# A change to a kernel

A Trainium2 kernel in raw Bass. Each change is traced through the code before it is run; then its result is given, and at the end why.

## The inputs

From the reference program:

~~~python
D_MODEL = 1024
BATCH = 1
SEQ = 512
DEPTH = 2
N_A_LAYERS = DEPTH // 2
N_B_LAYERS = DEPTH - N_A_LAYERS
HEAD_DIM = 128
GDN_HEADS = 6
GDN_WIDTH = GDN_HEADS * HEAD_DIM
CONV_WIDTH = 4
CHUNK = 64
FOX_HEADS = 6
FOX_WIDTH = FOX_HEADS * HEAD_DIM
Q_BLOCK = 128
MEM_LEN = 256
MEM_HEADS = 4
MEM_HEAD_DIM = 64
MEM_WIDTH = MEM_HEADS * MEM_HEAD_DIM
MIX_WIDTH = GDN_WIDTH + MEM_WIDTH
A_IN_WIDTH = 4 * GDN_WIDTH + 2 * GDN_HEADS + MEM_WIDTH
B_IN_WIDTH = FOX_WIDTH + MEM_WIDTH
KV_WIDTH = 2 * FOX_WIDTH + FOX_HEADS
FFN_HIDDEN = 2816
EPS = 1e-6
NEG_INF = -1e30
kernel_name = "yoco_gdn_fox_macaron_memory"
~~~

The reference program's inputs, by name, type and shape:

~~~text
x: float32 [1, 512, 1024]
mem: float32 [1, 256, 1024]
ffn1_norm: float32 [2, 1024]
ffn1_w_gate_up: float32 [2, 1024, 5632]
ffn1_w_down: float32 [2, 2816, 1024]
mix_norm: float32 [2, 1024]
ffn2_norm: float32 [2, 1024]
ffn2_w_gate_up: float32 [2, 1024, 5632]
ffn2_w_down: float32 [2, 2816, 1024]
gdn_w_in: float32 [1, 1024, 3340]
gdn_conv: float32 [1, 4, 2304]
gdn_A_log: float32 [1, 6]
gdn_dt_bias: float32 [1, 6]
gdn_out_norm: float32 [1, 128]
fox_w_in: float32 [1, 1024, 1024]
w_out: float32 [2, 1024, 1024]
mem_norm: float32 [1024]
mem_w_kv: float32 [2, 1024, 512]
kv_norm: float32 [1024]
kv_w: float32 [1024, 1542]
kv_b_f: float32 [6]
final_norm: float32 [1024]
~~~

## The kernel

This version passes the check below. Parts that the changes do not touch are left out, as marked.

~~~python
import math
from contextlib import ExitStack
import concourse.bass as bass
from concourse import mybir
F32 = mybir.dt.float32
F32R = mybir.dt.float32r
ALU = mybir.AluOpType
ACT = mybir.ActivationFunctionType
AX_X = mybir.AxisListType.X
P = 128
D_MODEL = 1024
SEQ = 512
# ... lines 13 to 25 left out
KT = D_MODEL // P
# ... lines 27 to 39 left out
MEM_AFTER = (4, 5, 6, 7)
MEM_VALUES_AFTER = 8
HEAD_UNITS = 10
BLOCK = 32
# ... lines 44 to 49 left out
K_UNITS, Q_UNITS, V_UNITS, QM_UNIT, Z_UNITS = (1, 2, 3), (4, 5, 6), (7, 8, 9), 10, (11, 12, 13)
# ... lines 51 to 70 left out
PAIRS = KT // 2
BLOCK_W = PAIRS * P
DIRECT_W = 3 * BLOCK_W
T4, T2, T3 = 0, 1, 2
S1, S2, S4, S3 = 0, 1, 2, 3
DONE = 5
# ... lines 77 to 79 left out
LATE_T = 1
# ... lines 81 to 84 left out
def unit_plan(phases):
    first_unit, first_group, sizes = {}, {}, []
# ... lines 87 to 89 left out
        first_unit[name], first_group[name] = len(sizes), group
# ... lines 91 to 112 left out
def build_trunk(nc, mem, x, ffn1_norm, ffn1_gu, ffn1_down, mix_norm, ffn2_norm, ffn2_gu, ffn2_down,
# ... lines 114 to 116 left out
    first_unit, first_group, unit_words = unit_plan(phases)
# ... lines 118 to 129 left out
    fed_by = {"up0": "xtr0", "gdnin0": "down0", "up1": "wout0", "kv0": "down1", "up2": "kv0",
              "foxin0": "down2", "up3": "wout1"}
    with ExitStack() as ctx:
# ... lines 133 to 258 left out
        core = Region(x_at, X_BYTES)
# ... lines 260 to 346 left out
        raw_in = [sem(f"raw_in{s}") for s in range(2)]
# ... lines 348 to 367 left out
        pool_sum, dve_sum = sem("pool_sum"), sem("dve_sum")
        direct_hi, direct_lo, sums_hi, sums_lo = (sem(n) for n in (
            "direct_hi", "direct_lo", "sums_hi", "sums_lo"))
        product_done, part_taken, gate_step, half_scaled = (sem(n) for n in (
# ... lines 372 to 424 left out
        def slot(u0):
            return u0 % 2
        feeds = {feeder: name for name, feeder in fed_by.items()}
        def seven_index(name):
            return SEVEN.index(name)
        def units_before(name):
            return NP * seven_index(name) - HEAD_UNITS
        def sums_made(name):
            return units_before(name) + seven_index(name) - 1
        def whole_first(name):
            return fed_by[name] in second_half
        def pair_step(feeder, kk, step):
            done = LATE_T
# ... lines 438 to 455 left out
        def weights_landed(u0, i=0):
            return 32 * (u0 // 2 + 1) + 32 * i
        block = ctx.enter_context(nc.Block())
        @block.sync
        def _(sp):
            def load(u0, parts, i=0, summed=None):
# ... lines 462 to 465 left out
                for dst, src in parts:
                    sp.dma_start(dst, src).then_inc(raw_in[slot(u0)], 16)
# ... lines 468 to 480 left out
            for name in phases:
                kind, idx = name[:-1], int(name[-1])
                u = first_unit[name]
                if kind == "xtr":
# ... lines 485 to 497 left out
                    for gu in (0, 1):
                        sp.dma_start(first_w[:, half:, gu, :],
                                     ffn_gu[0][:, half:, gu * FFN:gu * FFN + P]).then_inc(raw_in[0], 16)
# ... lines 501 to 604 left out
        def _(pe):
# ... lines 606 to 671 left out
            def operands(name):
                def of(kk):
                    even, odd, lo_cols, hi_cols = 2 * kk, 2 * kk + 1, slice(0, TOK), slice(TOK, SEQ)
                    if name == "B11":
                        return x_hi[:, even, lo_cols], x_lo[:, even, lo_cols]
                    if name == "T1":
                        return x_hi[:, even, hi_cols], x_lo[:, even, hi_cols]
                    if name == "B21":
                        return x_hi[:, odd, lo_cols], x_lo[:, odd, lo_cols]
                    if name == "B22":
                        return x_hi[:, odd, hi_cols], x_lo[:, odd, hi_cols]
                    t = {"T4": T4, "T2": T2, "T3": T3}[name]
                    return t_x[:, t, 0, kk, :], t_x[:, t, 1, kk, :]
                return of
# ... lines 686 to 690 left out
            def direct_at(u, q):
                return lambda kk: (slot(u), (3 * kk + q) * P)
            def sum_at(u, r):
                return lambda kk: (slot(u + 1), r * BLOCK_W + kk * P)
            def seven_regions(g0):
                b = bank_of(g0)
                lo_cols, hi_cols = slice(0, TOK), slice(TOK, SEQ)
# ... lines 698 to 700 left out
            def seven_product(dst, weights, x_of):
                for kk in range(PAIRS):
                    last = seven_part(dst, weights, x_of, kk, first=True, last=True)
                return last
            def whole_unit(name, u, g):
                x, b, s = seven_index(name), bank_of(g), slot(u)
                late = second_half[fed_by[name]]
                pe.wait_ge(lo_ready, u + 1)
                bank_free(g)
                for kk in range(PAIRS):
                    pe.wait_ge(pair_ready, pair_step(fed_by[name], kk, 3))
                    for c in (2 * kk, 2 * kk + 1) if kk else (1, 0):
                        for o in range(2):
# ... lines 714 to 723 left out
                            if c == KT - 1 and o == 0:
                                last.then_inc(product_done, DONE - 2)
                        if c in (4, 5):
                            last.then_inc(product_done, 1)
                last.then_inc(unit_done, 1)
            def seven_first(name, u, g):
                x = seven_index(name)
                to = seven_regions(g)
                early_sum = lambda kk: (slot(u), DIRECT_W + kk * P)
                last_pair = PAIRS - 1
                def part(product, weights, operand, kk, first=False, last=False):
                    return seven_part(to[product], weights, operands(operand), kk, first=first, last=last)
                pe.wait_ge(direct_lo, units_before(name) + 1)
                bank_free(g)
                for kk in range(last_pair):
                    pe.wait_ge(pair_ready, pair_step(fed_by[name], kk, 2))
                    pe.wait_ge(t_ready, PAIRS * x + kk + 1)
                    part(2, direct_at(u, 2), "B21", kk, first=True)
                    part(1, direct_at(u, 0), "B11", kk, first=True)
                    if kk == 0:
                        pe.wait_ge(sums_lo, sums_made(name) + 1)
                    part(5, early_sum, "T1", kk, first=True)
                    done = part(4, direct_at(u, 1), "T4", kk)
                done.then_inc(product_done, 1)
                pe.wait_ge(sums_lo, sums_made(name) + 2)
# ... lines 749 to 755 left out
                pe.wait_ge(pair_ready, pair_step(fed_by[name], last_pair, 2))
                part(2, direct_at(u, 2), "B21", last_pair)
                part(1, direct_at(u, 0), "B11", last_pair)
                part(5, early_sum, "T1", last_pair)
                pe.wait_ge(t_ready, PAIRS * x + last_pair + 1)
                part(4, direct_at(u, 1), "T4", last_pair, last=True).then_inc(product_done, 1)
                part(3, sum_at(u, S4), "B22", last_pair, last=True).then_inc(product_done, 1)
                part(6, sum_at(u, S2), "T2", last_pair, last=True).then_inc(product_done, 2)
                part(7, sum_at(u, S3), "T3", last_pair, last=True).then_inc(unit_done, 1)
            def seven_unit(name, u, g, n, i=0, spread=False):
                x = seven_index(name)
                to = seven_regions(g + n)
                pe.wait_ge(direct_lo, units_before(name) + n + 1 + 2 * i)
# ... lines 769 to 778 stand in the diff
                seven_product(to[5], sum_at(u, S1), operands("T1")).then_inc(product_done, 1)
                seven_product(to[6], sum_at(u, S2), operands("T2")).then_inc(product_done, 1)
                pe.wait_ge(lo_ready, u + n + 1 + 2 * i)
                pe.wait_ge(part_taken, units_before(name) + n + 1 + 2 * i)
                seven_product(to[3], sum_at(u, S4), operands("B22")).then_inc(product_done, 1)
                seven_product(to[7], sum_at(u, S3), operands("T3")).then_inc(unit_done, 1)
# ... lines 785 to 828 left out
            for name in phases:
                kind, idx = name[:-1], int(name[-1])
                u, g = first_unit[name], first_group[name]
# ... lines 832 to 855 left out
                elif name == "up0":
# ... lines 857 to 864 left out
                    for n in range(HEAD_UNITS):
                        nu = first_up_unit(n)
                        if n == 0:
                            unit(u, g, x_hi, x_lo, feed=KT * feeds_before[fed_by[name]], turn=turn_x)
# ... lines 869 to 916 left out
                elif kind == "up":
                    if whole_first(name):
# ... lines 919 to 921 left out
                    seven_unit(name, u, g, 1, spread=whole_first(name))
# ... lines 923 to 925 left out
                elif name == LAST_DOWN:
# ... lines 927 to 942 left out
                    for x in range(2):
                        for n, tiles in enumerate(LAST_TILES):
# ... lines 945 to 956 left out
                            for i, tokens in enumerate(groups):
                                if x == 0 and n == 0:
                                    pe.wait_ge(evac, g - 1 + i)
                                for k_at, c in enumerate(tiles):
                                    for t in tokens:
                                        toks = slice(t * P, (t + 1) * P)
                                        cols = slice(k_at * HALF_COLS, (k_at + 1) * HALF_COLS)
# ... lines 964 to 980 left out
                elif kind == "gdnin":
                    bz, by = bank_of(g + Z_UNITS[0]), bank_of(g + QM_UNIT)
# ... lines 983 to 1200 left out
                elif name == "wout0":
                    def mix_column(n, c, first, last, outs=range(2)):
                        hi, lo = gdn_mixed(c)
                        s = slot(u + n)
                        for o in outs:
                            at = c * 2 * P + o * P
                            done = split_products(ps[:, bank_of(g + n) + o, :], w_hi[s][:, at:at + P],
                                                  w_lo[s][:, at:at + P], hi, lo, first, last)
                        if last:
                            done.then_inc(unit_done, 1)
# ... lines 1211 to 1237 left out
                elif name == "wout1":
# ... lines 1239 to 1286 left out
                    for n in (2, 3):
# ... lines 1288 to 1292 left out
                        for c in range(KT):
                            if n == 2 and c == KT // 2:
                                pe.wait_ge(lo_ready, u + n + 1)
                            for o in range(2):
                                done = column(n, c, o, first=c == 0, last=c == KT - 1)
                        done.then_inc(unit_done, 1)
                elif kind == "kv":
                    stacked_unit(u, g, KT * feeds_before[fed_by[name]])
                    for n in range(1, 1 + HEADS):
                        unit(u + n, g + n, x_hi, x_lo, release=n == HEADS,
                             beside=(lambda c: c == 0 and spread_sum(fed_by[name])) if n == 1 else None,
                             part=LEAD_PARTS[name] if n == 1 else None)
                elif kind == "foxin":
# ... lines 1306 to 1381 left out
                    unit(u, g, x_hi, x_lo, feed=KT * feeds_before[fed_by[name]])
                    spread_sum(fed_by[name])
# ... lines 1384 to 1404 left out
        def _(act):
            def round_hi_part(u, part):
                s, half = slot(u), unit_words[u] // 2
                if part == 0:
                    act.wait_ge(raw_in[s], weights_landed(u))
# ... lines 1410 to 1413 left out
            def round_hi(u, i=0):
                if not isinstance(u, int) or u < units:
                    n, s = unit_words[u], slot(u)
                    act.wait_ge(raw_in[s], weights_landed(u, i))
# ... lines 1418 to 1425 left out
            def square_free(name, c, i=0):
                done = KT * sums_before[name] + c
                if done >= 2:
                    act.wait_ge(sum_ready, done - 1 + 2 * i)
# ... lines 1430 to 1460 left out
            def even_hi(name, kk):
                act.wait_ge(t_sum_ready, 4 * (PAIRS * seven_index(feeds[name]) + kk) + 1)
                nc.scalar.activation(x_hi[:, 2 * kk, :], even_f[name][:, kk, :], ACT.Copy).then_inc(pair_hi_ready, 1)
            def t_hi(name, kk):
                act.wait_ge(t_sum_ready, 4 * (PAIRS * seven_index(feeds[name]) + kk) + 4)
                nc.scalar.activation(t_x[:, :, 0, kk, :], t_f[:, :, 1, kk, :], ACT.Copy).then_inc(t_hi_ready, 1)
            def direct_round(u, m, pairs=slice(0, PAIRS), i=0):
                return nc.scalar.activation(direct(w_hi, slot(u))[:, pairs],
                                            direct_blocks(slot(u + m))[:, pairs, 1:4, :], ACT.Copy)
# ... lines 1470 to 1475 stand in the diff
                direct_round(u, 0).then_inc(direct_hi, 1)
                act.wait_ge(pool_sum, 2 * units_before(name) + 1)
                sum_round(slot(u), S1, S2, DIRECT_W).then_inc(sums_hi, 1)
            def seven_lead_more(name, u, columns):
                act.wait_ge(dve_sum, 2 * units_before(name) + 2)
                columns()
                sum_round(slot(u + 1), S2, S3, BLOCK_W).then_inc(sums_hi, 1)
            def seven_lead_last(name, u):
                act.wait_ge(pool_sum, 2 * units_before(name) + 2)
# ... lines 1485 to 1491 left out
            for name in phases:
                kind, idx = name[:-1], int(name[-1])
                u, g = first_unit[name], first_group[name]
                gain = gain_after.get(name)
                if kind == "xtr":
                    def load_x(n):
                        cols = slice(X_COLS[n] * P, X_COLS[n + 1] * P)
# ... lines 1499 to 1512 left out
                    def round_quarter(i, signal):
                        words = slice(i * FULL_UNIT // 4, (i + 1) * FULL_UNIT // 4)
                        nc.scalar.activation(w_hi[0][:, words], raw[0][:, words], ACT.Copy).then_inc(signal, 1)
                    for c in range(KT):
# ... lines 1517 to 1524 left out
                        if c == 3:
                            act.wait_ge(raw_in[0], weights_landed(0))
# ... lines 1527 to 1538 left out
                    act.wait_ge(raw_in[1], weights_landed(1))
# ... lines 1540 to 1554 left out
                elif kind == "up":
                    before = units_before(name)
                    done = DONE * before
                    if name == "up0":
# ... lines 1559 to 1562 left out
                        for n in range(HEAD_UNITS - 1):
# ... lines 1564 to 1566 left out
                            else:
                                act.wait_ge(raw_in[slot(u + nu + 2)], weights_landed(u + nu + 2))
                                act.wait_ge(unit_done, u + nu + 1)
                                direct_round(u + nu + 2, 0).then_inc(direct_hi, 1)
# ... lines 1571 to 1591 left out
                    def take_first(n, j, i=0, closed=1):
                        act.wait_ge(product_done, done + DONE * n + closed + 2 * DONE * i)
                        nc.scalar.activation(first_taken[:, j, :], ps[:, bank_of(g + n), 0:TOK],
                                             ACT.Copy).then_inc(part_taken, 2 if n == 1 and normed else 1)
                    def silu(n, j, i=0):
                        steps = 3 if n == 0 and normed else 0
# ... lines 1598 to 1600 left out
                    def take_whole():
                        act.wait_ge(unit_done, u + 1)
                        act.wait_ge(sum_ready, KT * (sums_before[fed_by[name]] + 1))
# ... lines 1604 to 1610 left out
                    def first_sums(n, product, i=0):
                        act.wait_ge(pool_sum, 2 * (before + n) + 1 + 4 * i)
                        act.wait_ge(dve_sum, 2 * (before + n) + 1 + 4 * i)
                        if n == 1 and normed:
                            sum_round(slot(u + 1), S1, S4, 0).then_inc(sums_hi, 3)
                        else:
                            act.wait_ge(product_done, product + 2 * DONE * i)
                            sum_round(slot(u + 1), S1, S4, 0).then_inc(sums_hi, 1)
                    def split_hi(n):
                        k = tile_at(n)
                        act.wait_ge(prod_ready, NP * idx + n + 1)
                        if k == T4_TILES:
                            act.wait_ge(product_done, done + DONE * (NP - 1) + 2)
                        if k == T2_TILES:
                            act.wait_ge(product_done, done + DONE * (NP - 1) + 4)
# ... lines 1626 to 1629 left out
                        if k == TAKEN_TILES:
                            act.wait_ge(evac, g + NP)
                        nc.scalar.activation(hid_hi[:, k, :], hid[:, k, :], ACT.Copy).then_inc(hid_hi_ready, 1)
                    def next_direct(n, i=0):
# ... lines 1634 to 1640 stand in the diff
                            act.wait_ge(product_done, done + DONE * n + 2 + 2 * DONE * i)
                            direct_round(u, n + 1, i=i).then_inc(direct_hi, 1)
                    def step(n, j, i=0, split=None):
# ... lines 1644 to 1652 stand in the diff
                            silu(0, 0)
                            first_sums(3, at + 4)
                            silu(1, 1)
                            return
                        if n:
                            if n > 1:
                                silu(n - 1, 1 - j, i)
                            take_first(n, j, i)
# ... lines 1661 to 1670 stand in the diff
                        act.wait_ge(dve_sum, 2 * (before + n) + 1)
                        act.wait_ge(unit_done, u + n)
                        sum_round(slot(u + 1), S1, S4, 0).then_inc(sums_hi, 1)
                        nc.scalar.activation(x_hi[:, 0:KT:2, TOK:], even_f["xtr0"][:, :, TOK:],
# ... lines 1675 to 1679 left out
                        take_first(n, n % 2)
                        next_direct(n)
                        first_sums(n + 1, done + DONE * n + 4)
                    normed = fed_by[name] != "kv0"
# ... lines 1684 to 1704 left out
                    take_first(NP - 1, 1)
                    for n in range(FREE_TILES, FREE_TILES + PAIRS):
                        split_hi(n)
                    act.wait_ge(product_done, done + DONE * (NP - 1) + 2)
# ... lines 1709 to 1783 left out
                elif kind == "gdnin":
                    qkv = [t[:, 2 * n:2 * n + 2, :] for t in (k, q, v) for n in range(HEADS // 2)]
                    tiles = [2 * m + o for m in (*range(3, 6), *range(0, 3), *range(6, 9)) for o in range(2)]
                    by = 2 * ((g + QM_UNIT) % 2)
# ... lines 1788 to 1799 left out
                    def token_values(m):
                        act.wait_ge(v_turned, m + 1)
                        b = (4, 6, by)[m]
# ... lines 1803 to 1805 left out
                    def values_ready(m):
                        act.wait_ge(u_prod, m + 1)
                        nc.scalar.activation(two_banks(v_tok, m), ps[:, by:by + 2, :], ACT.Copy).then_inc(u_ready, 1)
                    def token_keys(m):
                        act.wait_ge(k_turned, m + 1)
                        b = (4, 6, by)[m]
# ... lines 1812 to 1816 left out
                    for n in range(11):
                        if n == 0:
                            root_mean_square(fed_by[name], rstd[:])
# ... lines 1820 to 1927 left out
                elif name == "wout0":
                    for n in range(KT // 2):
# ... lines 1930 to 1935 left out
                        act.wait_ge(evac, g + n + 1)
                        even_source(name, n)
                        odd_hi(name, n)
                        late_hi(name, n)
# ... lines 1940 to 1945 stand in the diff
                    def memory_hi(t):
                        act.wait_ge(ma_pv, MT + t + 1)
                        nc.scalar.activation(fmem_hi[:, t, :], ps[:, (b1 + 1, 4)[t], :],
                                             ACT.Copy).then_inc(mix_hi, 1)
# ... lines 1950 to 1962 left out
                    for n in range(KT // 2):
# ... lines 1964 to 1967 left out
                        act.wait_ge(evac, g + n + 1)
                        even_source(name, n)
                        odd_hi(name, n)
                        late_hi(name, n)
# ... lines 1972 to 1977 stand in the diff
                    for n in range(1 + HEADS):
                        up = u + HEADS + 1
                        if n == HEADS:
                            act.wait_ge(unit_done, up)
                            odd_hi(name, PAIRS - 1)
                            even_hi(name, PAIRS - 1)
                            seven_lead_last(feeds[name], up)
                        elif n == HEADS - 1:
                            seven_lead(feeds[name], up)
# ... lines 1987 to 1999 left out
                        if n == HEADS - 1:
# ... lines 2001 to 2004 left out
                            seven_lead_more(feeds[name], up,
                                            lambda: act.wait_ge(x_free, N_REL * releases[name] + HEADS))
                elif kind == "foxin":
                    b1 = 2 * ((g + 1) % 2)
                    root_mean_square(fed_by[name], rstd[:])
# ... lines 2010 to 2041 left out
        def _(dve):
            def cut_lo_part(u, part, hi_parts=None, part_signal=None):
# ... lines 2044 to 2048 left out
                cols = slice(part * half, (part + 1) * half)
# ... lines 2050 to 2076 left out
            def scaled(dst, g0, outs, scale, tokens=SEQ, signal=None):
                src = ps[:, bank_of(g0):bank_of(g0) + outs, 0:tokens]
                by = scale.rearrange("p (o n) -> p o n", o=1).broadcast_to([P, outs, tokens])
                nc.vector.tensor_tensor(dst, src, by, ALU.mult).then_inc(evac, 1)
            def pair_columns(name, kk):
                at = 4 * (PAIRS * seven_index(feeds[name]) + kk)
                gain = gain_after[name] + 2 * kk
                even_gain, odd_gain = gains[:, gain:gain + 1], gains[:, gain + 1:gain + 2]
                src, even, odd = even_f[name], h[:, 2 * kk, :], h[:, 2 * kk + 1, :]
                t2 = t_f[:, T2, 1, kk, :]
                def t_one():
                    dve.wait_ge(even_ready, at // 4 + 1)
                    nc.vector.scalar_tensor_tensor(src[:, kk, TOK:], even[:, TOK:], even_gain, src[:, kk, 0:TOK],
                                                   op0=ALU.mult, op1=ALU.subtract).then_inc(t_sum_ready, 1)
                def t_two():
                    dve.wait_ge(t_sum_ready, at + 1)
                    nc.vector.scalar_tensor_tensor(t2, odd[:, TOK:], odd_gain, src[:, kk, TOK:],
                                                   op0=ALU.mult, op1=ALU.subtract).then_inc(t_sum_ready, 1)
                def t_four_three():
                    dve.wait_ge(t_sum_ready, at + 2)
                    nc.vector.scalar_tensor_tensor(t_f[:, T4, 1, kk, :], odd[:, 0:TOK], odd_gain, t2,
                                                   op0=ALU.mult, op1=ALU.subtract).then_inc(t_sum_ready, 1)
                    nc.vector.tensor_tensor(t_f[:, T3, 1, kk, :], t2, src[:, kk, 0:TOK],
                                            ALU.subtract).then_inc(t_sum_ready, 1)
                def odd_lo():
                    dve.wait_ge(pair_hi_ready, pair_step(name, kk, 1))
                    nc.vector.scalar_tensor_tensor(x_lo[:, 2 * kk + 1, :], odd, odd_gain,
                                                   x_hi[:, 2 * kk + 1, :].bitcast(F32), op0=ALU.mult,
                                                   op1=ALU.subtract).then_inc(pair_ready, 1)
                def late_lo():
                    dve.wait_ge(pair_hi_ready, pair_step(name, kk, 2))
                    nc.vector.scalar_tensor_tensor(second_half[name][:, 1, kk, :], even[:, TOK:], even_gain,
                                                   second_half[name][:, 0, kk, :].bitcast(F32), op0=ALU.mult,
                                                   op1=ALU.subtract).then_inc(pair_ready, 1)
                def even_lo():
                    dve.wait_ge(pair_hi_ready, pair_step(name, kk, 3 if name in second_half else 2))
                    nc.vector.tensor_tensor(x_lo[:, 2 * kk, :], src[:, kk, :], x_hi[:, 2 * kk, :].bitcast(F32),
                                            ALU.subtract).then_inc(pair_ready, 1)
                def t_lo():
                    dve.wait_ge(t_hi_ready, at // 4 + 1)
                    nc.vector.tensor_tensor(t_x[:, :, 1, kk, :], t_f[:, :, 1, kk, :], t_x[:, :, 0, kk, :].bitcast(F32),
                                            ALU.subtract).then_inc(t_ready, 1)
                return t_one, t_two, t_four_three, odd_lo, even_lo, t_lo, late_lo
            def add_square(name, c):
                done = KT * sums_before[name] + c
                dve.wait_ge(sq_ready, done + 1)
                if c == 0:
                    dve.wait_ge(sum_zero, sums_before[name])
                else:
# ... lines 2126 to 2141 stand in the diff
                nc.vector.tensor_tensor(by_pair(sums[:, S2, :]), by_pair(sums[:, S1, :]), blocks[:, :, 1, :],
                                        ALU.subtract).then_inc(dve_sum, by)
                dve.wait_ge(dve_sum, at + 1 + 4 * i)
                nc.vector.tensor_tensor(by_pair(sums[:, S4, :]), blocks[:, :, 3, :], by_pair(sums[:, S2, :]),
                                        ALU.subtract).then_inc(dve_sum, 1)
            def direct_cut(u, m, pairs=slice(0, PAIRS)):
# ... lines 2148 to 2153 stand in the diff
                                        w_hi[s][:, cols].bitcast(F32), ALU.subtract).then_inc(signal, by)
            def seven_lead(name, u):
                dve.wait_ge(direct_hi, sums_made(name) + 1)
                direct_cut(u, 0).then_inc(direct_lo, 1)
                dve.wait_ge(sums_hi, sums_made(name) + 1)
                sum_cut(slot(u), S1, S2, DIRECT_W, sums_lo)
            def seven_lead_more(name, u):
                dve.wait_ge(sums_hi, sums_made(name) + 2)
# ... lines 2162 to 2183 left out
            for name in phases:
                kind, idx = name[:-1], int(name[-1])
                u, g = first_unit[name], first_group[name]
                gain = gain_after.get(name)
                if kind == "xtr":
# ... lines 2189 to 2191 left out
                    def cut_quarter(i, signal):
                        words = slice(i * FULL_UNIT // 4, (i + 1) * FULL_UNIT // 4)
# ... lines 2194 to 2237 left out
                elif kind == "up":
                    before = units_before(name)
                    done = DONE * before
                    normed = fed_by[name] != "kv0"
# ... lines 2242 to 2248 left out
                    if name == "up0":
# ... lines 2250 to 2257 left out
                        for n in range(HEAD_UNITS - 1):
# ... lines 2259 to 2262 left out
                            else:
                                second_sum(name, u + len(MEM_AFTER), n + 2)
                                dve.wait_ge(direct_hi, 1)
                                direct_cut(u + nu + 2, 0).then_inc(direct_lo, 1)
                            if n in MEM_AFTER:
                                t_one, t_two, t_four_three, _, _, t_lo, _ = pair_columns("xtr0", MEM_AFTER.index(n))
                                t_one()
                                t_two()
                                t_four_three()
                                t_lo()
# ... lines 2273 to 2303 left out
                    def steps_before(n):
                        return 4 * (before + n) - (1 if n == 1 and normed else 0)
                    def partial_sums(n, j, i=0):
                        b = bank_of(g + n)
                        up, gate = gate_up[:, j, 1, :], gate_up[:, j, 0, :]
                        dve.wait_ge(part_taken, before + n + 1 + 2 * i)
                        dve.wait_ge(product_done, done + DONE * n + 4 + 2 * DONE * i)
                        product_read(n, i)
                        nc.vector.tensor_tensor(two_halves(up), over_heads(first_taken[:, j, :], 2),
                                                two_halves(ps[:, b + 1, :]), ALU.add).then_inc(
                                                    gate_step, 4 if n == 1 and normed else 1)
                        dve.wait_ge(gate_step, steps_before(n) + 1 + 8 * i)
                        nc.vector.tensor_tensor(two_halves(gate), over_heads(up[:, TOK:], 2),
                                                two_halves(ps[:, b + 4, :]), ALU.add).then_inc(gate_step, 1)
                    def up_second(n, j, i=0):
                        dve.wait_ge(product_done, done + DONE * (n + 1) + 2 * DONE * i)
                        dve.wait_ge(gate_step, steps_before(n) + 2 + 8 * i)
                        nc.vector.tensor_tensor(gate_up[:, j, 1, TOK:], gate_up[:, j, 0, TOK:],
                                                ps[:, bank_of(g + n), TOK:], ALU.add).then_inc(gate_step, 1)
# ... lines 2323 to 2335 left out
                    def first_sums(n, i=0):
                        dve.wait_ge(sums_hi, sums_made(name) + n + 2 + 2 * i)
                        sum_cut(slot(u + 1), S1, S4, 0, sums_lo, by=3 if n == 1 and normed else 1)
# ... lines 2339 to 2343 left out
                    def next_direct(n, i=0):
                        if n == 0:
                            dve.wait_ge(direct_hi, sums_made(name) + 2)
                            direct_cut(u, 1, slice(0, PAIRS - 1))
# ... lines 2348 to 2361 stand in the diff
                        if n > 1 and not (n == 2 and normed):
                            gate_scale(n - 1, 1 - j, i)
# ... lines 2364 to 2370 stand in the diff
                            next_direct(0)
                        second_sum(name, u, n + 1, i)
                        if split is not None:
                            split_lo(split)
                        if n == 0:
                            dve.wait_ge(direct_hi, sums_made(name) + 3)
                            direct_cut(u, 1, slice(PAIRS - 1, PAIRS)).then_inc(direct_lo, 1)
                        else:
                            next_direct(n, i)
                        if n == 2 and normed:
                            gate_scale(1, 1)
                        if n == 1 and not normed:
# ... lines 2383 to 2386 left out
                        partial_sums(n, j, i)
                        first_sums(n + 1, i)
                        up_second(n, j, i)
                    def first_step(n):
                        plain_gates(n - 1, u + n - 1, g + n - 1)
                        first_sums(n)
# ... lines 2393 to 2397 left out
                        second_sum(name, u, n + 1)
                        next_direct(n)
                        partial_sums(n, n % 2)
                        first_sums(n + 1)
                        up_second(n, n % 2)
                    tail = NP - 1 - FREE_TILES
                    if name == "up0":
# ... lines 2405 to 2408 left out
                        with dve.Fori(0, (NP - HEAD_UNITS) // 2 - 2) as i:
                            for j in range(2):
                                step(HEAD_UNITS + 2 + j, j, i)
# ... lines 2412 to 2418 stand in the diff
                            step(n, n % 2)
                        with dve.Fori(0, (tail - 4) // 2) as i:
                            for j in range(2):
                                step(4 + j, j, i)
# ... lines 2423 to 2430 left out
                    partial_sums(NP - 1, 1)
                    for n in range(FREE_TILES + PAIRS, FREE_TILES + 2 * PAIRS - 2):
                        split_lo(n)
                    up_second(NP - 1, 1)
# ... lines 2435 to 2439 left out
                elif name == LAST_DOWN:
                    squares, norms = KT * sums_before[name], sums_before[name]
                    def half(x):
                        return slice(x * HALF_COLS, (x + 1) * HALF_COLS)
# ... lines 2444 to 2484 left out
                elif kind == "down":
                    def step(m, j, i=0):
# ... lines 2487 to 2499 left out
                        if leads:
                            cut_lo_part(u + 2 * m + 3, 0, LEAD_PARTS[feeds[name]], part_lo)
# ... lines 2502 to 2512 left out
                elif kind == "gdnin":
                    reciprocal_of_rms(fed_by[name], rstd[:])
# ... lines 2515 to 2547 left out
                    bz, by = bank_of(g + Z_UNITS[0]), bank_of(g + QM_UNIT)
# ... lines 2549 to 2585 left out
                    def keys_ready(m):
                        dve.wait_ge(w_prod, m + 1)
                        nc.vector.tensor_copy(k[:, 2 * m:2 * m + 2, :], ps[:, by:by + 2, :]).then_inc(w_ready, 1)
# ... lines 2589 to 2599 left out
                    for n in range(10):
                        dve.wait_ge(unit_done, u + n + 1)
                        b0 = bank_of(g + n)
                        if n == 0:
                            nc.vector.tensor_tensor(a_row[0:HEADS, :], ps[0:HEADS, b0, :],
                                                    rstd[0:HEADS, :], ALU.mult)
                            rows = slice(ROW_B, ROW_B + HEADS)
                            nc.vector.tensor_tensor(a_row[rows, :], ps[rows, b0, :], rstd[rows, :], ALU.mult)
                            for r0 in (0, ROW_B):
                                low_rows = slice(STACK + r0, STACK + r0 + HEADS)
# ... lines 2610 to 2664 left out
                    def odd_head(dst, m, signal):
                        dve.wait_ge(signal, m + 1)
                        b = (4, 6, by)[m] + 1
# ... lines 2668 to 2765 left out
                    def out_lo(a, b):
                        s, cols = slot(u + 15), slice(a * 2 * P, b * 2 * P)
# ... lines 2768 to 2796 left out
                elif name == "wout0":
                    for n in range(KT // 2):
# ... lines 2799 to 2808 left out
                        if n:
                            add_square(name, 2 * n - 1)
                        feed_pair(name, n)
                elif name == "wout1":
# ... lines 2813 to 2831 left out
                    for n in range(KT // 2):
# ... lines 2833 to 2843 left out
                        if n:
                            add_square(name, 2 * n - 1)
                        feed_pair(name, n)
                elif kind == "kv":
                    reciprocal_of_rms(fed_by[name], rstd[:])
                    for n in range(1 + HEADS):
                        dve.wait_ge(unit_done, u + n + 1)
                        up = u + HEADS + 1
                        if n == HEADS:
                            odd_lo, even_lo = pair_columns(name, PAIRS - 1)[3:5]
                            odd_lo()
                            even_lo()
                        if n == 0:
# ... lines 2857 to 2859 left out
                            low_rows = slice(STACK, STACK + HEADS)
# ... lines 2861 to 2878 left out
                        if 1 <= n <= PAIRS:
                            t_one, t_two, t_four_three, _, _, t_lo = pair_columns(name, n - 1)[:6]
                            t_one()
                            t_two()
                            t_four_three()
                            t_lo()
                        if n == HEADS - 1:
                            seven_lead(feeds[name], up)
                            second_sum(feeds[name], up, 0)
                            for kk in range(PAIRS - 1):
                                odd_lo, even_lo = pair_columns(name, kk)[3:5]
                                odd_lo()
                                even_lo()
                            seven_lead_more(feeds[name], up)
                        if n == HEADS:
                            seven_lead_last(up)
                elif kind == "foxin":
                    b0, b1 = bank_of(g), bank_of(g + 1)
                    reciprocal_of_rms(fed_by[name], rstd[:])
# ... lines 2898 to 2961 left out
        def _(pool):
# ... lines 2963 to 2970 left out
            def add_square(name, b, c, tokens=SEQ, i=0):
                done = KT * sums_before[name] + c
                pool.wait_ge(sq_ready, done + 1 + 2 * i)
                if done >= 1:
                    pool.wait_ge(sum_ready, done + 2 * i)
                nc.gpsimd.tensor_tensor(square_sum[:, 0:tokens], square_sum[:, 0:tokens],
                                        gate_up[:, b, 0, 0:tokens], ALU.add).then_inc(sum_ready, 1)
# ... lines 2978 to 2982 left out
            def first_sum(u, n, free, i=0, by=1):
                blocks = direct_blocks(slot(u + n))
                pool.wait_ge(raw_in[slot(u + n)], weights_landed(u + n, i))
                if free is not None:
                    pool.wait_ge(sums_lo, free + 2 * i)
                nc.gpsimd.tensor_tensor(by_pair(sums[:, S1, :]), blocks[:, :, 0, :], blocks[:, :, 2, :],
                                        ALU.add).then_inc(pool_sum, by)
# ... lines 2990 to 2995 left out
            for name in phases:
                kind, idx = name[:-1], int(name[-1])
                u = first_unit[name]
                if kind == "up":
                    before, sums_used = units_before(name), sums_made(name)
# ... lines 3001 to 3005 left out
                    def after_second(n, i=0):
                        pool.wait_ge(dve_sum, 2 * (before + n) + 2 + 4 * i)
                    def after_direct(n, i=0):
                        pool.wait_ge(direct_lo, before + n + 1 + 2 * i)
                    def step(n, j, i=0):
                        if n or fed_by[name] == "kv0":
                            first_sum(u, n + 1, sums_used + n + 2, i)
                        if n == 2:
                            product(0, 0)
                        if n > 1:
                            after_second(n + 1, i)
                            product(n - 1, 1 - j, i)
                        after_direct(n + 1, i)
                        if n == 0 and whole_first(name):
                            after_second(1)
                        third_sum(u, n + 1, i)
                    if name == "up0":
                        u = u + len(MEM_AFTER)
                        for n in range(HEAD_UNITS - 1):
                            if n == HEAD_UNITS - 2:
                                pool.wait_ge(unit_done, u + n)
# ... lines 3027 to 3051 left out
                elif kind == "down" and name != LAST_DOWN:
                    clear_sum(name)
                    with pool.Fori(0, KT // 2) as i:
                        for j in range(2):
                            add_square(name, j, j, i=i)
                elif kind == "gdnin":
                    pool.wait_ge(sum_done, sums_before[fed_by[name]])
# ... lines 3059 to 3074 left out
                    def substitute(js):
                        for j in js:
                            below, done = BLOCK - 1 - j, j + 1
                            shape = [BLOCKS * SOLVES, below, done]
                            tmp = tri_tmp[0:BLOCKS * SOLVES, 0:below * done].rearrange("k (i c) -> k i c", c=done)
                            by_row = m[:, j, j + 1:BLOCK].rearrange("k (i o) -> k i o", o=1).broadcast_to(shape)
                            row = m[:, j:j + 1, 0:done].broadcast_to(shape)
                            tri_op(nc.gpsimd.tensor_tensor(tmp, by_row, row, ALU.mult))
                            rest = m[:, j + 1:BLOCK, 0:done]
# ... lines 3084 to 3117 left out
                elif kind == "wout":
                    clear_sum(name)
                    pool.wait_ge(evac, first_group[name] + 1)
                    first_sum(u + KT // 2, 1, None, by=3)
# ... lines 3122 to 3161 left out
~~~

## The check

Each version is built for the chip and then run in the instruction-level simulator with its race detector on. The run must end, and the outputs must be finite and agree with the reference within bounds. A version can fail by a data race, a semaphore race, a deadlock, NaN or inf, wrong values, a read of memory that it has not written, or a refusal by the build. The simulator fills memory that was never written with NaN and refuses most reads of bytes that still belong to an earlier tile. The race detector takes semaphore waits and drains, with what follows from them, as order. Queue order serves between TensorE's matmuls and transposes, except in the row-tile case below; on another engine it does not order a compute instruction's write after an earlier compute instruction's read, whatever the distance. It also counts as data races, when nothing orders them, two engines on one PSUM bank and 32-partition quadrant, reads included; two matmuls from different row tiles of one tiling mode into one bank and quadrant; and two Pool instructions in which different Q7 cores both read or both write the same 16 partitions, the cores being counted from each operand's start partition. A wait on an engine's compute instruction covers its earlier compute instructions. Most reads of SBUF or PSUM bytes last written under another tensor's name are refused, padding included.

## Change 1, to the kernel above

~~~diff
--- before.py
+++ after.py
@@ -769,10 +769,13 @@
                 bank_free(g + n, i)
                 seven_product(to[1], direct_at(u, 0), operands("B11")).then_inc(product_done, 1)
                 if spread:
+                    seven_product(to[2], direct_at(u, 2), operands("B21"))
                     spread_sum(fed_by[name], bank=bank_of(g) + 5)
                     pe.wait_ge(t_ready, PAIRS * (x + 1))
-                seven_product(to[4], direct_at(u, 1), operands("T4"))
-                seven_product(to[2], direct_at(u, 2), operands("B21")).then_inc(product_done, 1)
+                    seven_product(to[4], direct_at(u, 1), operands("T4")).then_inc(product_done, 1)
+                else:
+                    seven_product(to[4], direct_at(u, 1), operands("T4"))
+                    seven_product(to[2], direct_at(u, 2), operands("B21")).then_inc(product_done, 1)
                 pe.wait_ge(sums_lo, sums_made(name) + n + 2 + 2 * i)
                 if name == "up0" and n == HEAD_UNITS:
                     pe.wait_ge(pair_ready, LATE_T)
@@ -1470,6 +1473,13 @@
             def sum_round(s, r0, r1, at):
                 return nc.scalar.activation(w_hi[s][:, at:at + (r1 - r0) * BLOCK_W], sums[:, r0:r1, :].rearrange(
                     "p r n -> p (r n)"), ACT.Copy)
+            def whole_lead(name):
+                u, done = first_unit[name], DONE * units_before(name)
+                act.wait_ge(raw_in[slot(u + 1)], weights_landed(u + 1))
+                act.wait_ge(product_done, done + 1)
+                direct_round(u, 1, slice(0, PAIRS - 1)).then_inc(direct_hi, 2)
+                act.wait_ge(product_done, done + 2)
+                direct_round(u, 1, slice(PAIRS - 1, PAIRS)).then_inc(direct_hi, 1)
             def seven_lead(name, u):
                 act.wait_ge(raw_in[slot(u)], weights_landed(u))
                 act.wait_ge(unit_done, u - 1)
@@ -1634,7 +1644,7 @@
                         act.wait_ge(raw_in[slot(u + n + 1)], weights_landed(u + n + 1, i))
                         if n == 0:
                             act.wait_ge(product_done, done + 1)
-                            direct_round(u, 1, slice(0, PAIRS - 1)).then_inc(direct_hi, 2 if normed else 1)
+                            direct_round(u, 1, slice(0, PAIRS - 1)).then_inc(direct_hi, 1)
                             act.wait_ge(product_done, done + 2)
                             direct_round(u, 1, slice(PAIRS - 1, PAIRS)).then_inc(direct_hi, 1)
                         else:
@@ -1644,9 +1654,16 @@
                         at = done + DONE * n
                         if n:
                             last_sums(n, i)
+                        if n == 0 and normed:
+                            first_sums(1, None)
+                            return
                         if n == 1 and normed:
+                            take_first(1, 1)
+                            next_direct(1)
                             root_mean_square(fed_by[name], rstd[:], bank=bank_of(g) + 5)
                             take_whole()
+                            first_sums(2, at + 4)
+                            return
                         if n == 2 and normed:
                             take_first(2, 0)
                             next_direct(2)
@@ -1661,10 +1678,10 @@
                         if split is not None:
                             split_hi(split)
                         next_direct(n, i)
-                        if n == 0 and not normed:
+                        if n == 0:
                             take_first(0, 0, closed=3)
                         first_sums(n + 1, at + 4, i)
-                        if n == 1 and not normed:
+                        if n == 1:
                             silu(0, 0)
                     def first_step(n):
                         act.wait_ge(pool_sum, 2 * (before + n) + 1)
@@ -1940,6 +1957,8 @@
                         even_hi(name, n)
                         for c in (2 * n, 2 * n + 1):
                             square(name, c % 2, c, h[:, c, :])
+                        if n == PAIRS - 1:
+                            whole_lead(feeds[name])
                         t_hi(name, n)
                 elif name == "wout1":
                     b1 = 2 * ((g + 1) % 2)
@@ -1972,6 +1991,8 @@
                         even_hi(name, n)
                         for c in (2 * n, 2 * n + 1):
                             square(name, c % 2, c, h[:, c, :])
+                        if n == PAIRS - 1:
+                            whole_lead(feeds[name])
                         t_hi(name, n)
                 elif kind == "kv":
                     root_mean_square(fed_by[name], rstd[:])
@@ -2126,16 +2147,6 @@
                     dve.wait_ge(sum_ready, done)
                 nc.vector.tensor_tensor(square_sum[:], square_sum[:], gate_up[:, c % 2, 0, :],
                                         ALU.add).then_inc(sum_ready, 1)
-            def feed_pair(name, kk):
-                t_one, t_two, t_four_three, odd_lo, even_lo, t_lo, late_lo = pair_columns(name, kk)
-                t_one()
-                odd_lo()
-                late_lo()
-                even_lo()
-                t_two()
-                t_four_three()
-                add_square(name, 2 * kk)
-                t_lo()
             def second_sum(name, u, m, i=0, by=1):
                 blocks, at = direct_blocks(slot(u + m)), 2 * (units_before(name) + m)
                 dve.wait_ge(pool_sum, at + 1 + 4 * i)
@@ -2148,6 +2159,25 @@
                 return nc.vector.tensor_tensor(direct(w_lo, slot(u))[:, pairs],
                                                direct_blocks(slot(u + m))[:, pairs, 1:4, :],
                                                direct(w_hi, slot(u))[:, pairs].bitcast(F32), ALU.subtract)
+            def feed_pair(name, kk):
+                t_one, t_two, t_four_three, odd_lo, even_lo, t_lo, late_lo = pair_columns(name, kk)
+                t_one()
+                odd_lo()
+                late_lo()
+                even_lo()
+                t_two()
+                t_four_three()
+                add_square(name, 2 * kk)
+                if kk == PAIRS - 1:
+                    fed = feeds[name]
+                    u = first_unit[fed]
+                    dve.wait_ge(direct_hi, sums_made(fed) + 2)
+                    direct_cut(u, 1, slice(0, PAIRS - 1))
+                    dve.wait_ge(direct_hi, sums_made(fed) + 3)
+                    direct_cut(u, 1, slice(PAIRS - 1, PAIRS)).then_inc(direct_lo, 2)
+                    add_square(name, KT - 1)
+                    second_sum(fed, u, 1, by=3)
+                t_lo()
             def sum_cut(s, r0, r1, at, signal, by=1):
                 cols = slice(at, at + (r1 - r0) * BLOCK_W)
                 nc.vector.tensor_tensor(w_lo[s][:, cols], sums[:, r0:r1, :].rearrange("p r n -> p (r n)"),
@@ -2348,14 +2378,6 @@
                         else:
                             dve.wait_ge(direct_hi, sums_made(name) + n + 3 + 2 * i)
                             direct_cut(u, n + 1).then_inc(direct_lo, 1)
-                    def whole_step():
-                        dve.wait_ge(direct_hi, sums_made(name) + 2)
-                        direct_cut(u, 1, slice(0, PAIRS - 1))
-                        dve.wait_ge(direct_hi, sums_made(name) + 3)
-                        direct_cut(u, 1, slice(PAIRS - 1, PAIRS)).then_inc(direct_lo, 2)
-                        second_sum(name, u, 1, by=3)
-                        add_square(fed_by[name], KT - 1)
-                        first_sums(1)
                     def step(n, j, i=0, split=None):
                         if n and not (n == 1 and normed):
                             gates(n - 1, 1 - j, i)
@@ -2364,7 +2386,13 @@
                         if n:
                             last_sums(n, i)
                         if n == 1 and normed:
+                            next_direct(1)
+                            second_sum(name, u, 2)
                             reciprocal_of_rms(fed_by[name], rstd[:])
+                            first_sums(2)
+                            partial_sums(1, 1)
+                            up_second(1, 1)
+                            return
                         if n == 2 and normed:
                             gate_scale(0, 0)
                         if n == 0:
@@ -2412,7 +2440,7 @@
                         step(NP - 2, 0)
                     else:
                         if normed:
-                            whole_step()
+                            first_sums(1)
                         else:
                             step(0, 0)
                         for n in range(1, 4):
~~~

### Trace

1. The hunks in order.
- PE `seven_unit`, `spread` case: product 2 moves ahead of `spread_sum`, and product 4 carries the second `product_done`.
- ACT `whole_lead` is new: two `direct_round(u, 1, ...)` calls into `w_hi[slot(u)]`, `direct_hi` +2 then +1.
- ACT `next_direct(0)` now always adds 1 for its first round.
- ACT `step(0)` and `step(1)` for `normed` are reordered, with early returns.
- The tail conditions of ACT `step` lose `not normed`.
- ACT `wout0` and `wout1` call `whole_lead` at n = 3, before `t_hi`.
- DVE `feed_pair` at kk = 3 takes in the direct cuts, `add_square(7)` and `second_sum(fed, u, 1, by=3)`. `whole_step` goes, and `first_sums(1)` stands in its place.
- DVE `step(1)` for `normed` becomes `next_direct(1)`, `second_sum(2)`, reciprocal, `first_sums(2)`, `partial_sums`, `up_second`.
- No Pool or SP line changes.

2. PE: does moving product 2 spoil a PSUM bank? The consumers show the layout: `first_taken` reads bank b, `up` adds bank b+1, `gate` adds bank b+4. Product 2 must stay off bank b, because ACT reads b after the first `product_done` while PE issues products 4 and 2. By the Winograd forms product 2 shares b+1 with product 6, and product 4 shares b+4 with 5. The orders 2 before 6 and 4 before 5 are unchanged, so the `has_written` history within a bank is unchanged. The Trainium skill (PSUM) makes that history per bank and quadrant. `spread_sum` keeps its bank `bank_of(g) + 5`.

3. Does the second `product_done` still mean that the direct weights are free? It is on product 4, after 1 and 2. The Trainium skill (TensorE) has MATMULs completing in program order, so the count covers all three. The operands of product 2 come from `x_hi` and `x_lo`, and `whole_unit` has already waited for every pair at step 3. Closed.

4. Can `whole_lead` overwrite weights that `whole_unit` still reads? Tile c occupies 256 words. Pairs 0 to 2 of the direct form occupy 3·3·128 = 1152 words, and tiles 0 to 4 cover 1280. The wait `done + 1` fires after c = 4. The whole direct form is 1536 words, exactly tiles 0 to 5, and `done + 2` fires after c = 5. DVE writes `w_lo` only after `direct_hi`, hence after the same products. Closed.

5. Can `whole_lead` deadlock before `t_hi(name, 3)`? It needs c = 4 and 5, which need pairs 0 to 2 at step 3. Those came from earlier `feed_pair` calls, and `whole_unit` needs no `t_ready`. The weights of unit u need `lo_ready` u+1, whose place in `wout` is left out. DVE at kk = 3 needs `direct_hi` +2 and +3, which ACT supplies before `t_hi`. `add_square(7)` needs a square that ACT issued before `whole_lead`. Then DVE reaches `t_lo`, whose input ACT makes next. No cycle appears in the printed lines.

6. Counts. `direct_hi`: base `sums_made`, +2, then +1, matching the DVE waits `+ 2` and `+ 3`. `direct_lo` +2 reaches before+2, which is PE's wait at n = 1. `second_sum(..., by=3)` lifts `dve_sum` from 2·before to 2·before+3 = at+1, then at+2. `sums_hi` +3 matches DVE `first_sums(1)`. `first_sums(1, None)` never evaluates `product`, because the `n == 1 and normed` branch comes first. Dropping `not normed` at the tail is safe, because the normed n = 0 and n = 1 calls return earlier.

7. `step(1)` for deadlock. ACT: `take_first(1, 1)` waits for done+6; `next_direct(1)` waits for done+7, after `spread_sum` and `t_ready`. Neither needs the reciprocal. `part_taken` rises by 2 before PE reaches product 3. DVE `next_direct(1)` waits for `direct_hi` +4, which ACT gives. `second_sum(2)` waits for Pool's `first_sum(u, 2, sums_used + 3)`, which needs `sums_lo` +3 from DVE `first_sums(1)`. No cycle.

8. `gate_up` reuse: DVE's `partial_sums(1, 1)` writes `gate_up[:, 1, 0]`, last read by `add_square(7)`. `partial_sums` waits for done+9, behind `spread_sum`, which consumes the squares' sum. Ordered, provided the left-out `spread_sum` body waits for that sum.

9. Who relied on the old order in DVE `step(1)`? The generic body runs `second_sum(name, u, n + 1, i)` and then `next_direct(n, i)`, so at n = 1 `direct_lo` = before+3 implied that `second_sum(2)` had finished. The new code runs `next_direct(1)` first, then `second_sum(name, u, 2)`. That increment now implies nothing about `second_sum(2)`.

10. Is anything on Pool using that implication? Pool `step` has `if n > 1: after_second(n + 1, i)`, then `after_direct(n + 1, i)`, then `if n == 0 and whole_first(name): after_second(1)`, then `third_sum(u, n + 1, i)`. At n = 0 in the whole case the direct cuts preceded `second_sum(1)`, so an explicit `after_second(1)` is there. At n > 1 there is an explicit wait too. At n = 1 there is only `after_direct(2)`: `direct_lo` ≥ before+3, which formerly covered `second_sum(2)` as an earlier DVE instruction. Now `third_sum(u, 2)` may run before `second_sum(2)` reads `blocks[:, :, 1, :]` and `blocks[:, :, 3, :]` of `raw[slot(u + 2)]`, or writes S2 and S4.

11. What does the lost edge protect? `third_sum` finishes the Pool count for the unit, 2(before+2)+2, and SP's `load(..., summed=None)` has a `summed` argument by which a raw slot is refilled. The body of `load` and of `third_sum` are left out. If the refill of slot(u) with unit u+4 waits on `pool_sum` through `third_sum`, then `second_sum(2)`, reading that same raw slot, has no order against the DMA. If `third_sum` reads a row of `sums`, the race is there instead.

12. Could `first_sum` of the same step cover it? It precedes `second_sum(2)`: DVE waits for `pool_sum` at+1 from it, which is the opposite direction. The next Pool wait on `dve_sum`, `after_second(3)`, comes a step later, too late for `third_sum(u, 2)`. Could S3 reuse be the sole reason for the `after_second` waits? At n = 0 in the whole case the earlier S3 readers are long past, so `after_second(1)` there points to the raw slot or the S2 data.

13. Weighing. Counts, banks and deadlock close in the printed lines. The open fault is the swapped `next_direct(1)` and `second_sum(2)`, with Pool's n = 1 trip lacking `after_second(2)`. It is independent of timing for a detector that takes only waits and drains, with what follows from them, as order here, and the unseen `load` is the only place that could add another edge. A data race on the raw slot is the forecast.

Verdict before the run: it fails with a data race (chance of passing: 27 in 100).

### Result

The version failed with a data race.

~~~text
RaceCondition: Single-core race (core 0)
WRITE(raw0_62) without proper synchronization with prior op READ(raw0_62) which is DVE instruction #578, but this WRITE is only synchronized with DVE instructions through #577. The current op is SDMA packets on HWDGE queue of SP (qSPDynamicHW) engines 0,1,2,3,4,5,6,7,8,9,10,11,12,13,14,15 (#150 on engine 0).
Prior Instruction I-10735 : DVE TensorTensor wait:S[pool_sum]>=29 out=[dt.float32@sums_81_set+512:[[2048, 128], [1, 512]]] in=[dt.float32@sums_81_set:[[2048, 128], [1, 512]], dt.float32@raw0_62_set+128:[[2048, 128], [512, 4], [1, 128]]] op=AluOpType.subtract  update:S[dve_sum]++1
Current Instruction I-423 :  SP DMACopy out=[dt.float32@raw0_62_set+128:[[2048, 128], [256, 8], [1, 128]], R64[SP_bcreg0_lo:SP_bcreg0_hi]] in=[dt.float32@in_ffn2_w_gate_up_set:R[SP_tmp_421][[5632, 128], [720896, 8], [1, 128]], R64[SP_bcreg0_lo:SP_bcreg0_hi]] queue=qSPDynamicHW mode=Copy oob_is_err=True cce_op=AluOpType.bypass single_packet=False ant_dge_precooked=True  update:S[raw_in0]+=16
~~~

## Trying a fix

Steps 9 to 11 found this fault. For `up1`, `before` is 12, so `pool_sum>=29` is `second_sum(name, u, 2)`, DVE #578. #577 is the cut of `next_direct(1)`, the last DVE instruction that `after_direct(2)` covers before `I-423` refills `raw0_62`. Pool's trip at n = 1 needs `after_second(2)`.

~~~diff
--- before.py
+++ after.py
@@ -3045,6 +3045,6 @@
                             product(n - 1, 1 - j, i)
                         after_direct(n + 1, i)
-                        if n == 0 and whole_first(name):
-                            after_second(1)
+                        if n < 2 and whole_first(name):
+                            after_second(n + 1)
                         third_sum(u, n + 1, i)
                     if name == "up0":
~~~

Pool will wait for `dve_sum` at 2·(before+2)+2 before `third_sum(u, 2)`, so its later `pool_sum` also covers both reads of the raw slot by `second_sum(2)`. That DVE work needs only Pool's `first_sum` of the same step, issued earlier, so no cycle arises and no count changes. The same condition serves `up3`. The risk is another fault of the reordered steps in left-out lines, such as `last_sums` or the reciprocal, hidden by the first race. Chance of passing: 78 in 100.

The patched version passed the check.

The run confirms that the added wait orders `second_sum(2)` before the refill and that no other fault shows; it was not run on a chip. The patch cures the fault and gives up any overlap of `third_sum(u, 2)` with `second_sum(2)`. "needs only Pool's `first_sum`" is false: `next_direct(1)` and its `direct_hi` wait stand ahead too, though `after_direct(2)` has already passed them. "its later `pool_sum`" guesses at the left-out bodies of `third_sum` and `load`.

## Why change 1 failed

The deciding rule comes from the check's statement: on these engines only semaphore waits and drains, with what follows from them, count as order. Before the change `direct_lo` at before+3 came from a DVE instruction behind `second_sum(name, u, 2)`, and a wait on it covered that earlier one.

On a chip nothing holds the DMA behind the DVE read either. Whether timing ever lets it win is not run.

The trace in hindsight. The forecast was right, and by the right cause. Steps 9 and 10 decided it. Step 11 named the SP refill conditionally, with `load` and `third_sum` left out; the message settles it for the raw slot.

Step 13 is false in "the unseen `load` is the only place that could add another edge": the body of `third_sum` is left out as well and could have held a wait.

Step 2's product-to-bank map beyond the printed reads, and step 8's trust in `spread_sum`, rest on left-out lines. The patched version keeps those lines and passes: it dispels step 5's doubt about `lo_ready` and bears out steps 6 and 7.

To carry over. When two instructions on one engine are swapped and the one that now comes first raises a semaphore that another engine waits on, list every wait on that semaphore and check which earlier reads and writes it used to cover, for instance reads of a buffer that a DMA refills.
